# A change to a kernel

A Trainium2 kernel in raw Bass. Each change is traced through the code before it is run; then its result is given, and at the end why.

## The inputs

From the reference program:

~~~python
D_MODEL = 1024
BATCH = 1
SEQ = 1024
DEPTH = 2
DEC_BATCH = 8
DEC_SEQ = 4
PAST_LEN = 1024
PAGE_SIZE = 128
MIX_WIDTH = D_MODEL
HEAD_DIM = 64
RET_HEADS = 4
RET_V = MIX_WIDTH // 4 // RET_HEADS
RET_QK = RET_V // 2
RET_THETA = 10000.0
HG_HEADS = 4
HG_V = MIX_WIDTH // 4 // HG_HEADS
HG_K = HG_V
SWA_HD = HEAD_DIM
SWA_HEADS = (MIX_WIDTH // 2) // SWA_HD
SWA_KV = 2
SWA_GROUP = SWA_HEADS // SWA_KV
WINDOW = 128
SWA_BUF = WINDOW
ROT_DIM = SWA_HD // 4
ROPE_THETA = 500000.0
CHUNK = 128
D_FF = 4 * D_MODEL
ALPHA = (2.0 * DEPTH) ** 0.25
BETA = (8.0 * DEPTH) ** -0.25
LN_EPS = 1e-5
RMS_EPS = 1e-6
IN_SPLITS = (RET_HEADS * RET_QK, RET_HEADS * RET_QK, RET_HEADS * RET_V, RET_HEADS * RET_V,
             HG_HEADS * HG_K, HG_HEADS * HG_K, HG_HEADS * HG_V, HG_HEADS * HG_V,
             SWA_HEADS * SWA_HD, SWA_KV * SWA_HD, SWA_KV * SWA_HD)
V_PARTS = (2, 6, 10)
IN_COLS = sum(IN_SPLITS)
kernel_name = 'hymba_retention_hgrn2_swa_deepnorm_step'
def setup_inputs(seed: int = 0) -> dict:
    key = jax.random.key(seed)
    ks = jax.random.split(key, 20)
    nrm = jax.random.normal
    col_scale = jnp.concatenate([jnp.full((c,), BETA if i in V_PARTS else 1.0, jnp.float32)
                                 for i, c in enumerate(IN_SPLITS)])
    return {
        'x_prompt': nrm(ks[0], (BATCH, SEQ, D_MODEL), jnp.float32),
        'x_sample': nrm(ks[1], (DEC_BATCH, DEC_SEQ, D_MODEL), jnp.float32),
        'state_ret': 0.5 * nrm(ks[2], (DEPTH, DEC_BATCH, RET_HEADS, RET_QK, RET_V), jnp.float32),
        'state_hgrn': 0.5 * nrm(ks[3], (DEPTH, DEC_BATCH, HG_HEADS, HG_K, HG_V), jnp.float32),
        'cache_swa_k': nrm(ks[4], (DEPTH, DEC_BATCH, SWA_BUF, SWA_KV, SWA_HD), jnp.float32),
        'cache_swa_v': nrm(ks[5], (DEPTH, DEC_BATCH, SWA_BUF, SWA_KV, SWA_HD), jnp.float32),
        'w_in': nrm(ks[6], (DEPTH, D_MODEL, IN_COLS), jnp.float32) * (D_MODEL ** -0.5) * col_scale,
        'w_out': nrm(ks[7], (DEPTH, MIX_WIDTH, D_MODEL), jnp.float32) * (MIX_WIDTH ** -0.5) * BETA,
        'swa_sinks': 0.5 * nrm(ks[8], (DEPTH, SWA_HEADS), jnp.float32),
        'hg_lb_raw': 0.1 * nrm(ks[9], (DEPTH, HG_HEADS * HG_K), jnp.float32),
        'hg_norm_w': 1.0 + 0.1 * nrm(ks[10], (DEPTH, HG_V), jnp.float32),
        'ln_mix_g': 1.0 + 0.1 * nrm(ks[11], (DEPTH, D_MODEL), jnp.float32),
        'ln_mix_b': 0.1 * nrm(ks[12], (DEPTH, D_MODEL), jnp.float32),
        'w_up': nrm(ks[13], (DEPTH, D_MODEL, D_FF), jnp.float32) * (D_MODEL ** -0.5),
        'w_down': nrm(ks[14], (DEPTH, D_FF, D_MODEL), jnp.float32) * (D_FF ** -0.5) * BETA,
        'ln_ffn_g': 1.0 + 0.1 * nrm(ks[15], (DEPTH, D_MODEL), jnp.float32),
        'ln_ffn_b': 0.1 * nrm(ks[16], (DEPTH, D_MODEL), jnp.float32),
    }
def setup_inputs(seed=0):
    import zlib
    import numpy as np
    out = dict(_drawn_inputs(seed))
    spreads = {}
    factors = {'swa_sinks': 125.339, 'hg_norm_w': 3.218}
    for name, (base, spread) in spreads.items():
        noise = np.random.default_rng([zlib.crc32(name.encode()), seed]).standard_normal(out[name].shape)
        drawn = base * np.exp(spread * noise) if base else spread * noise
        out[name] = __import__('jax').numpy.asarray(drawn.astype(out[name].dtype))
    for name, factor in factors.items():
        out[name] = (out[name] * factor).astype(out[name].dtype)
    return out
~~~

## The kernel

This version passes the check below. Parts that the changes do not touch are left out, as marked.

~~~python
from contextlib import ExitStack
from typing import NamedTuple
import numpy as np
import concourse.bass as bass
from concourse import mybir
F32 = mybir.dt.float32
F32R = mybir.dt.float32r
I32 = mybir.dt.int32
ALU = mybir.AluOpType
ACT = mybir.ActivationFunctionType
AX = mybir.AxisListType.X
P = 128
DM = 1024
KT = DM // P
DEPTH = 2
SEQ = 1024
NB, NL = 8, 4
ROWS_S = NB * NL
TOK = SEQ + ROWS_S
CHUNKS = SEQ // P
TILES = CHUNKS + 1
COLS = 2560
# ... lines 23 to 25 left out
FBLOCK = 256
# ... lines 27 to 32 left out
EARLY = 5
GROUP_B = 256
GROUPS_B = COLS // GROUP_B
LATE = TILES - EARLY
UNITS_B = LATE * GROUPS_B
RQ, RK, RG, HQ, HF, HGT, SQ, SK, SV = 0, 128, 256, 512, 768, 1024, 1280, 1792, 1920
RV, HI = 0, 256
# ... lines 40 to 51 left out
LG = [float(np.log1p(-(2.0 ** (-5.0 - h)))) for h in range(4)]
CONST = {}
# ... lines 54 to 60 stand in the diff
def shape_constants():
    p = np.arange(P)
    t = np.arange(P)
    c = np.zeros((P, NCONST), np.float32)
    def put(name, value):
        a, w = CONST[name]
        c[:, a:a + w] = np.asarray(value, np.float64).reshape(P, w)
# ... lines 68 to 85 left out
    put("kdec", np.exp((P - 1 - p)[:, None] * lg[None]) * 32 ** -0.5)
    put("kdecs", np.exp((NL - 1 - p % NL)[:, None] * lg[None]) * 32 ** -0.5)
    put("run", np.ones((P, 1)))
    put("runs", np.broadcast_to(t % NL != 0, (P, P)))
# ... lines 90 to 95 stand in the diff
        lo = blk * 2 * half
        m = (p[:, None] >= lo[None]) & (p[:, None] < lo[None] + half)
        lev[:, 0, i] = m
        lev[:, 1, i] = m if half < NL else 0
# ... lines 100 to 109 left out
class Steps:
    def __init__(self, sem, names):
        self.sem, self.names, self.next = sem, names.split(), 0
    def step(self, name):
        assert self.names[self.next] == name, (self.names[self.next], name)
        self.next = (self.next + 1) % len(self.names)
        return self.sem
    def at(self, name, n):
        return n * len(self.names) + (self.names.index(name) + 2)
    def before(self, n):
        return n * len(self.names) + 1
class Chunk(NamedTuple):
# ... lines 122 to 127 left out
    prompt: bool
UNITS = [(0, 0, 0), (0, 1, 0), (1, 0, 0), (1, 1, 0), (0, 0, 1), (0, 1, 1), (1, 0, 1), (1, 1, 1),
# ... lines 130 to 143 stand in the diff
def units_at(step, place):
    if (step, place) not in PLACES:
        return range(0), range(0)
    keys = list(PLACES)
# ... lines 148 to 152 left out
def build(nc, A):
    ctx = ExitStack()
    with ctx:
        where = [16512]
        def place(name, shape, dt, at):
            n = 4
            for s in shape[1:]:
                n *= s
            assert at + n <= 229344, (name, at + n)
            return nc.alloc_sbuf_tensor_at(name, shape, dt, offset=at), at + n
# ... lines 163 to 170 left out
        def sem(name):
            return ctx.enter_context(nc.semaphore(name))
# ... lines 173 to 195 left out
        u_raw, _ = place("u_raw", [P, KT, TOK], F32, X0 - 4 * KT * TOK)
# ... lines 197 to 203 left out
        def cst(name):
            a, w = CONST[name]
            return const[:, a - P:a - P + w]
# ... lines 207 to 209 left out
        acc_a, _ = place("acc_a", [P, KT, 512], F32, D0)
        acc_b, _ = place("acc_b", [P, KT, TOK - 512], F32, X0 + 103552)
# ... lines 212 to 214 left out
        wd_raw, _ = place("wd_raw", [P, 2, DM], F32, X0)
        wd_hi, _ = place("wd_hi", [P, 2, DM], F32R, X0 + 8192)
        wd_lo, _ = place("wd_lo", [P, 2, DM], F32R, X0 + 16384)
        wu_raw, _ = place("wu_raw", [P, KT, FBLOCK], F32, X0 + 24576)
        wu_hi, _ = place("wu_hi", [P, KT, FBLOCK], F32R, X0 + 32768)
        wu_lo, _ = place("wu_lo", [P, KT, FBLOCK], F32R, X0 + 40960)
        wu1_raw, _ = place("wu1_raw", [P, KT, FBLOCK], F32, X0)
        wu1_hi, _ = place("wu1_hi", [P, KT, FBLOCK], F32R, X0 + 8192)
        wu1_lo, _ = place("wu1_lo", [P, KT, FBLOCK], F32R, X0 + 16384)
        wdl_hi, _ = place("wdl_hi", [P, 2, DM], F32R, X0 + 32768)
        wdl_lo, _ = place("wdl_lo", [P, 2, DM], F32R, X0 + 40960)
        at = X0 + 49152
# ... lines 227 to 231 left out
        at = D0 + 16384
# ... lines 233 to 259 left out
        at = D0 + 16384
# ... lines 261 to 272 left out
        hv = [hv0, sb("hv1", [P, 512])]
# ... lines 274 to 287 left out
        g_eb = [sb(f"g_eb{i}", [P, 2, P]) for i in range(2)]
        g_qe = sb("g_qe", [P, 2, P])
        g_ka = sb("g_ka", [P, 2, P])
        g_kt = sb("g_kt", [P, 2, P])
# ... lines 292 to 297 left out
        hg_a = sb("hg_a", [P, 4, P])
        r_kT = sb("r_kT", [P, P])
        r_qx_at = sb.here[0]
        r_qx = sb("r_qx", [P, 4, P])
        rms_sq, _ = place("rms_sq", [P, 8, 64], F32, r_qx_at)
        r_qi = [sb(f"r_qi{i}", [P, P]) for i in range(2)]
        r_a = sb("r_a", [P, 4, P])
        r_kd = [sb(f"r_kd{i}", [P, 4, 32]) for i in range(2)]
        s_qT = sb("s_qT", [P, 4, P])
        s_kT = sb("s_kT", [P, 2, P])
        s_v = sb("s_v", [P, 2, P])
        st_r = sb("st_r", [P, 256])
        st_h = sb("st_h", [P, 2, P])
# ... lines 311 to 313 left out
        sk = sb("sk", [P, 8])
# ... lines 315 to 320 left out
        gate = [gate0, sb("gate1", [P, 2, 256])]
# ... lines 322 to 325 left out
        cat_h = sb("cat_h", [P, 512])
# ... lines 327 to 330 left out
        s0_r, at = place("s0_r", [P, NB, 64], F32, hb1_at)
        s0_h, at = place("s0_h", [P, 2, NB, 64], F32, at)
        spT, at = place("spT", [P, 2, P], F32, at)
        spN, at = place("spN", [P, 2, P], F32, at)
        assert at <= hv1_at
        ksm, _ = place("ksm", [P, 2, NB, P], F32, lev_at)
        sb = region(p0)
        ck = sb("ck", [P, NB, P])
        kdm, _ = place("kdm", [P, NB, P], F32, p0)
        qm_r, _ = place("qm_r", [P, 4, NB, ROWS_S], F32, sb.here[0])
        cv = sb("cv", [P, NB, P])
        qm_h, _ = place("qm_h", [P, 2, 2, NB, ROWS_S], F32, sb.here[0])
# ... lines 343 to 348 stand in the diff
        par_in = sem("par_in")
        phase_end = sem("phase_end")
        lbd = Steps(sem("bound_dve"), "max sub0 sub1 sum inv p0 p1 cum lb0 lb1")
        lba = Steps(sem("bound_act"), "exp")
        zd = Steps(sem("layer_dve"), "lb omlb kT r h lr")
        x0_in = [sem(f"x0_in{t}") for t in range(TILES)]
# ... lines 355 to 382 left out
        out_free = sem("out_free")
# ... lines 384 to 411 left out
        mpe = Steps(sem("heads_pe"), "kt lev1 lev0 o st")
        hd = Steps(sem("heads_dve"), "kt diag a " + " ".join(f"c{i}" for i in LEVEL_ORDER))
        md = Steps(sem("merge_dve"), "ss ms n0 n1 rstd sr rh")
        ma = Steps(sem("merge_act"), "sq ln r")
        cpe = Steps(sem("cat_pe"), "T")
# ... lines 417 to 420 left out
        wa = Steps(sem("window_act"), "e0 e1 e4 e5 skA e2 e3 e6 e7 skB n0 n1 n4 n5 n2 n3 n6 n7 TA TB0 TB hi")
# ... lines 422 to 430 stand in the diff
        s0_in = sem("s0_in")
# ... lines 432 to 442 left out
        def chunk_at(l, t):
            if not 0 <= t < TILES:
                return None
            return prompt_chunk(l, t // 2, t % 2) if t < CHUNKS else decode_chunk(l)
        def decode_chunk(l):
            return Chunk(n=l * TILES + CHUNKS, w=(l + 1) * CHUNKS, p=0, t=CHUNKS, rows=ROWS_S, loads=(l + 1) * 5,
                         prompt=False)
# ... lines 450 to 478 left out
        def _(sp):
            def load_wi(l, G):
# ... lines 481 to 484 left out
                to = u_raw[:, :, wi_first] if l and not G else wi_raw[:]
# ... lines 486 to 604 left out
            def mix(l):
# ... lines 606 to 611 left out
                def next_v(t):
                    sp.wait_ge(mpe.sem, mpe.at("st", first + t - 2))
                    load_v(t, t % 2, tile_rows(t))
                def dense(s, place):
                    late, out = units_at(s, place)
                    for v in late:
                        store_late(l, v)
                        if v % LATE == LATE - 1 and v // LATE + 2 < GROUPS_B:
                            load_late(l, v // LATE + 2)
                    for unit in out:
                        load_wo(l, unit + 2)
# ... lines 623 to 627 left out
                def late_rows():
                    for n in range(UNITS_B * (l + 1) - 3, UNITS_B * (l + 1)):
                        sp.wait_ge(l_stored[n % 3], late_stored(n))
# ... lines 631 to 641 stand in the diff
                    if s == 5:
# ... lines 643 to 654 stand in the diff
                    sp.dma_start(A["p_swa_k"][bass.ds(l, 1), :, :], rot_k[:, :, :]).then_inc(kv_out, 16)
                    sp.dma_start(A["p_swa_v"][bass.ds(l, 1), :, :], s_v[:, 1, :]).then_inc(kv_out, 16)
                    sp.wait_ge(gg.sem, gg.at("s1", n7))
                    sp.dma_start(s0_r[:], A["state_ret"][bass.ds(l, 1)].rearrange("l b h k v -> (h k) (l b) v"))\
                      .then_inc(s0_in, 16)
                    for pr in range(2):
                        sp.dma_start(s0_h[:, pr, :, :], A["state_hgrn"][bass.ds(l, 1), :, 2 * pr:2 * pr + 2, :, :]
                                     .rearrange("l b j k v -> (j k) (l b) v")).then_inc(s0_in, 16)
# ... lines 663 to 673 left out
                for h in range(4):
                    pr, j = h // 2, h % 2
# ... lines 676 to 774 left out
        def _(pe):
            def transpose(out, in_, rows):
                return nc.tensor.transpose(out, in_, ident[0:rows, 0:rows])
# ... lines 778 to 875 left out
            def mix(l):
# ... lines 877 to 880 left out
                        pe.wait_ge(md.sem, md.at("rh", h.n))
# ... lines 882 to 909 left out
                        pe.wait_ge(da.sem, da.at("o1", l))
                        pe.wait_ge(dd.sem, dd.at("o1", l))
# ... lines 912 to 941 left out
                            pe.wait_ge(hd.sem, hd.at("c0", h.n))
# ... lines 943 to 968 left out
                    pe.wait_ge(da.sem, da.at("ck", l))
# ... lines 970 to 978 left out
                def heads_out(c, f):
# ... lines 980 to 984 left out
                    if c.prompt:
                        pe.wait_ge(sdv.sem, sdv.before(c.w))
                        pe.wait_ge(zd.sem, zd.at("h", l))
                        nc.tensor.matmul(ps[:, 0, 0:256], r_qi[c.p][:], st_r[:], start=True, stop=False)
# ... lines 989 to 1015 stand in the diff
                    if f and f.prompt:
# ... lines 1017 to 1043 stand in the diff
                        pe.wait_ge(wd.sem, wd.at("h7", c.w))
                    else:
# ... lines 1046 to 1064 left out
                def decode_window(c):
                    pe.wait_ge(dd.sem, dd.at("p1", l))
                    for r in range(2):
                        transpose(ps[:, 4, r * P:(r + 1) * P], s_prob[:, r, 0:WIN], P)
                    for r in range(2):
                        last = transpose(ps[0:ROWS_S, 4, (2 + r) * P:(3 + r) * P], s_prob[:, r, WIN:WIN + ROWS_S], P)
                    last.then_inc(dpe.step("T"), 1)
# ... lines 1072 to 1083 stand in the diff
                    pe.wait_ge(md.sem, md.at("rh", c.n))
                    if f and f.prompt:
# ... lines 1086 to 1090 left out
                    last.then_inc(cpe.step("T"), 1)
                def dense(step, place):
                    late, out = units_at(step, place)
                    for v in late:
                        late_unit(l, v)
                    for unit in out:
                        out_unit(l, unit, unit, slice(0, 512))
# ... lines 1098 to 1293 left out
        def _(act):
# ... lines 1295 to 1300 left out
                act.wait_ge(spe.sem, spe.at("T", t))
# ... lines 1302 to 1317 left out
                    act.wait_ge(spe.sem, spe.at("T", split_no(l, which, t - 2)))
# ... lines 1319 to 1322 left out
                act.wait_ge(spe.sem, spe.at("T", split_no(l, which, t)))
# ... lines 1324 to 1341 left out
            def split_late(l, G):
                act.wait_ge(wl_in[G % 2], 16 * (GROUPS_B // 2 * l + G // 2 + 1))
                if G >= 2:
                    act.wait_ge(late_ready, UNITS_B * l + LATE * (G - 1))
                elif G == 0:
                    act.wait_ge(wi_lo_done, GROUPS * (l + 1))
                else:
                    for i in range(EARLY * GROUPS * (l + 1) - NHO, EARLY * GROUPS * (l + 1)):
                        act.wait_ge(h_stored[i % NHO], stored(l, i))
                copy(wl_hi[G % 2][:], wl_raw[G % 2][:]).then_inc(wl_hi_done, 1)
# ... lines 1352 to 1358 left out
            def project(l):
# ... lines 1360 to 1365 left out
                for G in range(GROUPS):
                    for t in range(EARLY):
# ... lines 1368 to 1389 left out
                        if G == GROUPS - 1 and t == 2:
                            split_late(l, 0)
# ... lines 1392 to 1398 stand in the diff
                    nc.scalar.activation(g_r[:], g_e[:], ACT.Ln, bias=1.0).then_inc(gh.step("l"), 1)
                    act.wait_ge(gh.sem, gh.at("l", c.n))
                    nc.scalar.activation(g_r[:], g_r[:], ACT.Exp, scale=-1.0).then_inc(gh.step("r"), 1)
                    act.wait_ge(hpe.sem, hpe.at("h", c.n))
# ... lines 1403 to 1408 stand in the diff
                    nc.scalar.activation(gate[c.p][:], gate[c.p][:], ACT.Exp, scale=-1.0).then_inc(gh.step("eg"), 1)
                    act.wait_ge(gh.sem, gh.at("eg", c.n))
                    nc.scalar.activation(gate[c.p][:], gate[c.p][:], ACT.Ln, bias=1.0).then_inc(gh.step("lg"), 1)
                    act.wait_ge(gh.sem, gh.at("lg", c.n))
                    nc.scalar.activation(gate[c.p][:], gate[c.p][:], ACT.Exp, scale=-1.0).then_inc(gh.step("rg"), 1)
                def front_copies(c):
                    act.wait_ge(tpe.sem, tpe.at("r", c.n))
                    act.wait_ge(rd.sem, rd.at("qi", c.n))
                    copy(r_kT[:], ps[:, 1, P:2 * P]).then_inc(ga.step("kTr"), 1)
                    copy(s_kT[:, c.p, :], ps[:, 1, 2 * P:3 * P]).then_inc(ga.step("kTs"), 1)
                    act.wait_ge(tpe.sem, tpe.at("q", c.n))
                    copy(s_qT[:], ps[:, 2, :].rearrange("p (a b) -> p a b", a=4)).then_inc(ga.step("qT"), 1)
                def front_sum(c):
                    act.wait_ge(gd.sem, gd.at("b1", c.n))
                    nc.scalar.activation(g_eb[c.p][:], g_b[:], ACT.Exp).then_inc(ga.step("eb"), 1)
                def front_levels(c):
                    act.wait_ge(gd.sem, gd.at("al6", c.n))
                    nc.scalar.activation(lev_x[:], lev_x[:], ACT.Exp).then_inc(ga.step("E"), 1)
# ... lines 1427 to 1432 stand in the diff
                def heads_root(c):
                    rows = c.rows
                    act.wait_ge(md.sem, md.at("ms", c.n))
# ... lines 1436 to 1438 left out
                def window_exps(c, wave):
                    act.wait_ge(wd.sem, wd.at(f"sk{wave}", c.w))
# ... lines 1441 to 1460 left out
                    act.wait_ge(dpe.sem, dpe.at("ckT", l))
                    copy(ckT[:], both(ps[:, 4:6, :])).then_inc(da.step("ck"), 1)
                def decode_exps(c):
                    act.wait_ge(dd.sem, dd.at("sk", l))
                    for r in range(2):
                        nc.scalar.activation(s_prob[:, r, :], s_prob[:, r, :], ACT.Exp, bias=nm[:, r:r + 1], scale=0.125,
                                             accum_out=ssum[:, r:r + 1]).then_inc(da.step(f"e{r}"), 1)
                    nc.scalar.activation(esk[:, 0:2], sk[:, 0:2], ACT.Exp).then_inc(da.step("sk"), 1)
                def decode_window(c):
                    rows = c.rows
                    act.wait_ge(dpe.sem, dpe.at("T", l))
# ... lines 1472 to 1481 stand in the diff
                    act.wait_ge(cpe.sem, cpe.at("T", c.n))
                    copy(u_hi[:, 0:4, c.t * P:c.t * P + c.rows], ps[:, 3, :].rearrange("p (k c) -> p k c", c=P)[:, :, 0:c.rows])\
                        .then_inc(ca.step("hi"), 1)
                def dense(step, place):
# ... lines 1486 to 1493 stand in the diff
                def mix_step(step):
                    g, f, h = chunk_at(l, step + 1), chunk_at(l, step), chunk_at(l, step - 1)
# ... lines 1496 to 1511 left out
                    if f and f.prompt:
                        window_exps(f, "B")
                        window_norm(f, "A")
                        window_norm(f, "B")
# ... lines 1516 to 1522 stand in the diff
                        decode_exps(f)
# ... lines 1524 to 1538 stand in the diff
            def split_wo(l, s):
# ... lines 1540 to 1546 left out
                copy(wo_hi[q][:], wo_raw(s)[:]).then_inc(wo_hi_done, 1)
# ... lines 1548 to 1670 left out
        def _(dve):
# ... lines 1672 to 1688 left out
                dve.wait_ge(lba.sem, lba.at("exp", 0))
# ... lines 1690 to 1711 left out
                dve.wait_ge(npe.sem, npe.at("T", n))
# ... lines 1713 to 1774 left out
            def mix(l):
# ... lines 1776 to 1778 left out
                v.tensor_scalar(omlb[:], lb[:], -1.0, 1.0, ALU.mult, ALU.add).then_inc(zd.step("omlb"), 1)
# ... lines 1780 to 1786 stand in the diff
                    dve.wait_ge(gh.sem, gh.at("r", c.n))
                    v.tensor_tensor(g_e[:], g_e[:], g_r[:], ALU.mult).then_inc(gc.step("s"), 1)
                    dve.wait_ge(gc.sem, gc.at("s", c.n))
                    dve.wait_ge(gp.sem, gp.before(c.n))
                    for j in range(2):
                        v.tensor_scalar(g_k[:, j, :], g_e[:, j, :], omlb[:, j:j + 1], None, ALU.mult)\
                            .then_inc(gc.step(f"k{j}"), 1)
# ... lines 1794 to 1799 stand in the diff
                        v.tensor_scalar(gate[c.p][:, j, :], hb[c.p][:, at:at + 256], -80.0, None, ALU.max)\
                            .then_inc(gc.step(f"c{j}"), 1)
                def split_late(G):
                    dve.wait_ge(wl_hi_done, GROUPS_B * l + G + 1)
                    v.tensor_tensor(wl_lo[G % 2][:], wl_raw[G % 2][:], wl_hi[G % 2][:], ALU.subtract)\
                        .then_inc(wl_lo_done[True], 1)
# ... lines 1806 to 1834 left out
                def front_levels(c):
# ... lines 1836 to 1850 left out
                    for i, half in enumerate(HALVES):
                        gb = g_b[:, :, :].rearrange("p a (k w) -> p (a k) w", w=2 * half)
                        to = lev_x[:, i, :, :].rearrange("p a (k w) -> p (a k) w", w=2 * half)
# ... lines 1854 to 1909 left out
                    v.tensor_tensor(sk[:, 0:2], sink, m[:, 0:2], ALU.subtract).then_inc(dd.step("sk"), 1)
                def front_silu(c):
                    x, to = hb[c.p], gate[c.p]
# ... lines 1913 to 1915 left out
                def heads_moments(c):
# ... lines 1917 to 1920 left out
                    v.tensor_scalar(rms_v[0:rows], rms[0:rows], 1.0 / 64, RMS_EPS, ALU.mult, ALU.add)\
                        .then_inc(md.step("ms"), 1)
# ... lines 1923 to 1926 left out
                def heads_merge(c):
                    rows = c.rows
                    dve.wait_ge(md.sem, md.at("rstd", c.n))
                    dve.wait_ge(rv.sem, rv.at("sw", c.n))
# ... lines 1931 to 1968 stand in the diff
                    dve.wait_ge(dd.sem, dd.at("den", l))
                    v.reciprocal(rden[:, 0:2], den[:, 0:2]).then_inc(dd.step("rden"), 1)
                    dve.wait_ge(dd.sem, dd.at("rden", l))
                    for r in range(2):
                        v.tensor_scalar(s_prob[:, r, :], s_prob[:, r, :], rden[:, r:r + 1], None, ALU.mult)\
                            .then_inc(dd.step(f"p{r}"), 1)
                    dve.wait_ge(dpe.sem, dpe.at("T", l))
                    v.tensor_copy(spT[:], ps[:, 4, 0:256].rearrange("p (a b) -> p a b", a=2)).then_inc(dd.step("T"), 1)
# ... lines 1977 to 1983 stand in the diff
                            .then_inc(dd.step(f"o{kv}"), 1)
                def window_low(c):
                    dve.wait_ge(wa.sem, wa.at("hi", c.w))
                    tok = slice(c.t * P, c.t * P + P)
# ... lines 1988 to 1994 left out
                def mix_step(step):
# ... lines 1996 to 2006 left out
                    if f:
                        front_levels(f)
                        if f.prompt:
                            front_masks(f, "A")
                        front_ret(f, h)
# ... lines 2012 to 2017 stand in the diff
                        front_masks(f, "B")
                        if step == 0:
                            split_late(3)
# ... lines 2021 to 2023 left out
                    if f and f.prompt:
                        window_sums(f, "B")
                    if h:
# ... lines 2027 to 2040 stand in the diff
                for step in range(TILES + 1):
                    mix_step(step)
# ... lines 2043 to 2080 left out
            def collect_last(l, part, d0, d1):
                w, at = 256 if part < 4 else 288, 256 * max(part - 1, 0)
                for d in range(d0, d1):
                    n = last_no(l, part, d)
                    dve.wait_ge(down_ready, n + 1)
                    to = acc(d, at, at + w)
# ... lines 2087 to 2282 left out
                        pool.wait_ge(rv.sem, rv.at("kd", n))
# ... lines 2284 to 2317 left out
            def split_late(l, G):
                pool.wait_ge(wl_hi_done, GROUPS_B * l + G + 1)
                g_.tensor_tensor(wl_lo[G % 2][:], wl_raw[G % 2][:], wl_hi[G % 2][:], ALU.subtract)\
                  .then_inc(wl_lo_done[G in LOW_DVE], 1)
# ... lines 2322 to 2384 left out
~~~

## The check

Each version is built for the chip and then run in the instruction-level simulator with its race detector on. The run must end, and the outputs must be finite and agree with the reference within bounds. A version can fail by a data race, a semaphore race, a deadlock, NaN or inf, wrong values, a read of memory that it has not written, or a refusal by the build. The simulator fills memory that was never written with NaN and refuses most reads of bytes that still belong to an earlier tile. The race detector takes semaphore waits and drains, with what follows from them, as order. Queue order serves between TensorE's matmuls and transposes, except in the row-tile case below; on another engine it does not order a compute instruction's write after an earlier compute instruction's read, whatever the distance. It also counts as data races, when nothing orders them, two engines on one PSUM bank and 32-partition quadrant, reads included; two matmuls from different row tiles of one tiling mode into one bank and quadrant; and two Pool instructions in which different Q7 cores both read or both write the same 16 partitions, the cores being counted from each operand's start partition. A wait on an engine's compute instruction covers its earlier compute instructions. Most reads of SBUF or PSUM bytes last written under another tensor's name are refused, padding included.

## Change 1, to the kernel above

~~~diff
--- before.py
+++ after.py
@@ -54,7 +54,7 @@
 _at = 0
 for _name, _w in (("ident", 128), ("sel", 2), ("band", 128), ("smask", 320), ("dec", 512), ("decs", 128),
                   ("inter", 128), ("inters", 128), ("kdec", 4), ("kdecs", 4), ("run", 1), ("runs", 128),
-                  ("bm", 256), ("tb", 8), ("hmask", 4)):
+                  ("bm", 256), ("tb", 8), ("hmask", 4), ("sum4", 32)):
     CONST[_name] = (_at, _w)
     _at += _w
 NCONST = _at
@@ -90,6 +90,7 @@
     put("bm", np.broadcast_to((np.arange(ROWS_S)[None] // NL == np.arange(NB)[:, None])[None], (P, NB, ROWS_S)))
     put("tb", p[:, None] // NL == np.arange(NB)[None])
     put("hmask", p[:, None] // 32 == np.arange(4)[None])
+    put("sum4", p[:, None] % 32 == np.arange(32)[None])
     lev = np.zeros((P, 2, NLEV, 64), np.int32)
     for i, half in enumerate(HALVES):
         blk, off = np.divmod(np.arange(64), half)
@@ -130,14 +131,15 @@
          (1, 0, 2), (1, 1, 2), (0, 0, 2), (0, 1, 2)]
 UNITS += [(b, f, c) for b in range(2, FBLOCKS) for f in range(2) for c in range(TCH)]
 UP_INDEX = {u: i for i, u in enumerate(UNITS)}
-PLACES = {(-1, "p"): 3, (-1, "q"): 2, (0, "a1"): 3, (0, "a2"): 2, (0, "b"): 1, (0, "c"): 1, (0, "d"): 2, (0, "e"): 1}
-PLACES |= {(s, x): n for s in (1, 2, 3) for x, n in (("a1", 2), ("a2", 2), ("b", 1), ("c", 1), ("d", 1))}
-PLACES |= {(4, "a1"): 2, (4, "a2"): 2}
+PLACES = {(-1, "p"): 3, (-1, "q"): 2, (0, "a1"): 3, (0, "a2"): 2, (0, "c"): 2, (0, "d"): 2, (0, "e"): 1}
+PLACES |= {(s, x): n for s in (1, 2, 3) for x, n in (("a1", 2), ("a2", 2), ("c", 2), ("d", 1))}
+PLACES |= {(4, "a1"): 2, (4, "c"): 2}
 PLACES |= {(s, x): 1 for s in (5, 6, 7) for x in ("a1", "c")}
 PLACES |= {(8, "a1"): 1, (8, "d"): 1}
 assert sum(PLACES.values()) == UNITS_B + KT
 LOW_BEFORE = {1: (4, 5), 2: (6, 7), 3: (8,)}
 LOW_AFTER = {3: (9,)}
+HIGH_AT = {LATE * (G - 1) + 1 - (G == 8): G for G in range(2, GROUPS_B)}
 LOW_DVE = (1, 2, 3)
 OUT_BEFORE = {5: 1, 6: 3, 7: 5, 8: 7}
 OUT_AFTER = {4: (0,), 5: (2,), 6: (4,), 7: (6,), 8: (8,)}
@@ -343,6 +345,7 @@
         ckT = sb("ckT", [P, NB, P])
         qxs = sb("qxs", [P, NB, 2, 4, NL])
         s_prob = sb("s_prob", [P, 2, WIN + ROWS_S])
+        parts, _ = place("parts", [P, 512], F32, r_qx_at)
         assert p1 <= mc0 and sb.here[0] <= mc0, (p1, sb.here[0], mc0)
         ps = ctx.enter_context(nc.psum_tensor("ps", [P, 8, 512], F32))
         const_in = sem("const_in")
@@ -422,9 +425,9 @@
         sdv = Steps(sem("state_dve"), "r0 r1 r2 r3 h0 h1 h2 h3")
         zp = Steps(sem("layer_pool"), "v")
         dp = Steps(sem("decode_pool"), "zh qh0 qh1 qh2 qh3 zr qr0 qr1 qr2 qr3 kd ks0 ks1")
-        dpe = Steps(sem("decode_pe"), "ckT s T o st_h")
+        dpe = Steps(sem("decode_pe"), "ckT s T w o parts st_r st_h")
         dd = Steps(sem("decode_dve"), "zx x0 x1 s mx m nm sk den rden p0 p1 T o0 o1 r0 r1 r2 r3 hm h0 h1 h2 h3")
-        da = Steps(sem("decode_act"), "ck e0 e1 sk T o0 o1")
+        da = Steps(sem("decode_act"), "ck e0 e1 sk T w o0 o1 parts")
         kv_out = sem("kv_out")
         state_out = sem("state_out")
         decode_out = sem("decode_out")
@@ -631,11 +634,15 @@
                     load_wo(l, 0)
                     load_wo(l, 1)
                 def step(s):
+                    if s == 7:
+                        last_rows()
                     dense(s, "a1")
                     if s == 4:
                         first_late_rows()
                     dense(s, "a2")
                     if s == 4:
+                        next_v(5)
+                        dense(s, "c")
                         late_rows()
                     if s != 3 and s + 2 < TILES:
                         next_h(s + 2)
@@ -643,12 +650,11 @@
                         for name, src in (("s_swa_k", "cache_swa_k"), ("s_swa_v", "cache_swa_v")):
                             sp.dma_start(A[name][bass.ds(l, 1), :, 0:WIN - NL, :],
                                          A[src][bass.ds(l, 1), :, NL:WIN, :]).then_inc(cache_out, 16)
-                    if s == 7:
-                        last_rows()
-                    if s and s + 1 < TILES:
+                    if s and s != 4 and s + 1 < TILES:
                         next_v(s + 1)
-                    for place in "bcde":
-                        dense(s, place)
+                    if s != 4:
+                        for place in "bcde":
+                            dense(s, place)
                 def last_rows():
                     sp.wait_ge(rp.sem, rp.at("kc", n7))
                     sp.wait_ge(rv.sem, rv.at("v", n7))
@@ -989,27 +995,20 @@
                     else:
                         pe.wait_ge(dp.sem, dp.at("qr3", l))
                         pe.wait_ge(s0_in, (l + 1) * 48)
+                        decode_heads_out(c)
+                        return
                     for h in range(4):
                         at = 64 * h
-                        if not c.prompt:
-                            for b in range(NB):
-                                nc.tensor.matmul(ps[0:rows, 0, at:at + 64], qm_r[:, h, b, :], s0_r[:, b, :],
-                                                 start=(b == 0), stop=False)
                         nc.tensor.matmul(ps[0:rows, 0, at:at + 64], r_a[0:rows, h, 0:rows],
-                                         x[0:rows, RV + at:RV + at + 64], start=False, stop=(h == 3 or not c.prompt))
+                                         x[0:rows, RV + at:RV + at + 64], start=False, stop=(h == 3))
                     for pr in range(2):
                         c0 = 256 + pr * P
-                        if c.prompt:
-                            nc.tensor.matmul(ps[:, 0, c0:c0 + P], g_qe[:, pr, :], st_h[:, pr, :], start=True, stop=False)
+                        nc.tensor.matmul(ps[:, 0, c0:c0 + P], g_qe[:, pr, :], st_h[:, pr, :], start=True, stop=False)
                         for j in range(2):
                             at = c0 + 64 * j
-                            if not c.prompt:
-                                for b in range(NB):
-                                    nc.tensor.matmul(ps[0:rows, 0, at:at + 64], qm_h[:, j, pr, b, :], s0_h[:, pr, b, :],
-                                                     start=(b == 0), stop=False)
                             last = nc.tensor.matmul(ps[0:rows, 0, at:at + 64], hg_a[0:rows, 2 * pr + j, 0:rows],
                                                     x[0:rows, HI + at - 256:HI + at - 192],
-                                                    start=False, stop=(j == 1 or not c.prompt))
+                                                    start=False, stop=(j == 1))
                     last.then_inc(mpe.step("o"), 1)
                     pe.wait_ge(rv.sem, rv.at("kd", c.n))
                     pe.wait_ge(hd.sem, hd.at("kt", c.n))
@@ -1017,27 +1016,53 @@
                         pe.wait_ge(ga.sem, ga.at("qT", f.n))
                     elif f:
                         pe.wait_ge(dd.sem, dd.at("x1", l))
-                    if c.prompt:
-                        nc.tensor.matmul(ps[:, 2, 0:256], r_kd[c.p][:, :, :].rearrange("p a b -> p (a b)"),
-                                         x[:, RV:RV + 256], start=True, stop=True)
-                        for pr in range(2):
-                            last = nc.tensor.matmul(ps[:, 2, 256 + pr * P:256 + (pr + 1) * P], g_kt[:, pr, :],
-                                                    x[:, HI + pr * P:HI + (pr + 1) * P], start=True, stop=True)
-                        last.then_inc(mpe.step("st"), 1)
-                    else:
-                        pe.wait_ge(dp.sem, dp.at("ks1", l))
-                        pe.wait_ge(out_free, 24 * l + KT)
+                    nc.tensor.matmul(ps[:, 2, 0:256], r_kd[c.p][:, :, :].rearrange("p a b -> p (a b)"),
+                                     x[:, RV:RV + 256], start=True, stop=True)
+                    for pr in range(2):
+                        last = nc.tensor.matmul(ps[:, 2, 256 + pr * P:256 + (pr + 1) * P], g_kt[:, pr, :],
+                                                x[:, HI + pr * P:HI + (pr + 1) * P], start=True, stop=True)
+                    last.then_inc(mpe.step("st"), 1)
+                def decode_heads_out(c):
+                    x, rows = hv[c.p], c.rows
+                    for h in range(4):
                         for b in range(NB):
-                            last = nc.tensor.matmul(ps[:, 4 + b // 2, (b % 2) * 256:(b % 2) * 256 + 256], kdm[0:rows, b, :],
-                                                    x[0:rows, RV:RV + 256], start=True, stop=True)
-                        last.then_inc(mpe.step("st"), 1)
-                        pe.wait_ge(dd.sem, dd.at("hm", l))
-                        for pr in range(2):
+                            r = slice(32 * (b % 4), 32 * (b % 4) + 32)
+                            nc.tensor.matmul(ps[r, 1, 64 * h:64 * h + 64], qm_r[:, h, b, :], s0_r[:, b, :],
+                                             start=(b < 4), stop=(b >= 4))
+                    for pr in range(2):
+                        for j in range(2):
+                            at = 256 + pr * P + 64 * j
                             for b in range(NB):
-                                last = nc.tensor.matmul(ps[:, 4 + 2 * pr + b // 4, (b % 4) * P:(b % 4) * P + P],
-                                                        ksm[0:rows, pr, b, :], x[0:rows, HI + pr * P:HI + (pr + 1) * P],
-                                                        start=True, stop=True)
-                        last.then_inc(dpe.step("st_h"), 1)
+                                r = slice(32 * (b % 4), 32 * (b % 4) + 32)
+                                last = nc.tensor.matmul(ps[r, 1, at:at + 64], qm_h[:, j, pr, b, :], s0_h[:, pr, b, :],
+                                                        start=(b < 4), stop=(b >= 4))
+                    last.then_inc(dpe.step("parts"), 1)
+                    pe.wait_ge(dp.sem, dp.at("kd", l))
+                    pe.wait_ge(out_free, 24 * l + KT)
+                    for b in range(NB):
+                        last = nc.tensor.matmul(ps[:, 4 + b // 2, (b % 2) * 256:(b % 2) * 256 + 256], kdm[0:rows, b, :],
+                                                x[0:rows, RV:RV + 256], start=True, stop=True)
+                    last.then_inc(dpe.step("st_r"), 1)
+                    pe.wait_ge(da.sem, da.at("parts", l))
+                    nc.tensor.matmul(ps[0:rows, 0, :], cst("sum4"), parts[:], start=True, stop=False)
+                    for h in range(4):
+                        at = 64 * h
+                        nc.tensor.matmul(ps[0:rows, 0, at:at + 64], r_a[0:rows, h, 0:rows],
+                                         x[0:rows, RV + at:RV + at + 64], start=False, stop=False)
+                    for h in range(4):
+                        at = 64 * h
+                        last = nc.tensor.matmul(ps[0:rows, 0, 256 + at:320 + at], hg_a[0:rows, h, 0:rows],
+                                                x[0:rows, HI + at:HI + at + 64], start=False, stop=(h == 3))
+                    last.then_inc(mpe.step("o"), 1)
+                    pe.wait_ge(dp.sem, dp.at("ks1", l))
+                    pe.wait_ge(dd.sem, dd.at("hm", l))
+                    for pr in range(2):
+                        for b in range(NB):
+                            last = nc.tensor.matmul(ps[:, 4 + 2 * pr + b // 4, (b % 4) * P:(b % 4) * P + P],
+                                                    ksm[0:rows, pr, b, :], x[0:rows, HI + pr * P:HI + (pr + 1) * P],
+                                                    start=True, stop=True)
+                    last.then_inc(dpe.step("st_h"), 1)
+                    pe.sem_inc(mpe.step("st"), 1)
                 def window_weights(c, h, wave):
                     pe.wait_ge(wa.sem, wa.at("n5" if wave == "A" else "n7", c.w))
                     if wave == "A":
@@ -1072,12 +1097,19 @@
                     pe.wait_ge(da.sem, da.at("T", l))
                     pe.wait_ge(dd.sem, dd.at("T", l))
                     pe.wait_ge(rv.sem, rv.at("v", c.n))
-                    for b in range(NB):
-                        r = slice(32 * (b % 4), 32 * (b % 4) + 32)
-                        nc.tensor.matmul(ps[:, 5, 32 * b:32 * b + 32], cv[:, b, :], spT[:, b // 4, r],
-                                         start=True, stop=False)
-                        last = nc.tensor.matmul(ps[:, 5, 32 * b:32 * b + 32], s_v[0:ROWS_S, 0, :],
-                                                spN[0:ROWS_S, b // 4, r], start=False, stop=True)
+                    for i in range(2):
+                        to = slice(P * i, P * i + P)
+                        for e in range(4):
+                            r = slice(32 * e, 32 * e + 32)
+                            nc.tensor.matmul(ps[r, 5, to], spT[:, i, r], cv[:, 4 * i + e, :], start=True, stop=False)
+                        for e in range(4):
+                            r = slice(32 * e, 32 * e + 32)
+                            last = nc.tensor.matmul(ps[r, 5, to], spN[0:ROWS_S, i, r], s_v[0:ROWS_S, 0, :],
+                                                    start=False, stop=True)
+                    last.then_inc(dpe.step("w"), 1)
+                    pe.wait_ge(da.sem, da.at("w", l))
+                    for i in range(2):
+                        last = transpose(ps[:, 4, i * P:(i + 1) * P], s_prob[:, i, 0:P], P)
                     last.then_inc(dpe.step("o"), 1)
                 def heads_transposed(c, f):
                     rows = c.rows
@@ -1392,7 +1424,7 @@
                     if G + 2 < GROUPS and not (l and G == 0):
                         split_wi(l, G + 2)
             def mix(l):
-                def gates(c):
+                def gates_sigmoid(c):
                     act.wait_ge(gc.sem, gc.at("clip", c.n))
                     nc.scalar.activation(g_e[:], g_e[:], ACT.Exp).then_inc(gh.step("e"), 1)
                     act.wait_ge(gh.sem, gh.at("e", c.n))
@@ -1403,6 +1435,7 @@
                     act.wait_ge(gp.sem, gp.before(c.n))
                     act.wait_ge(gc.sem, gc.at("clip", c.n))
                     copy(g_q[:], ps[:, 0, 256:512].rearrange("p (a b) -> p a b", a=2)).then_inc(gh.step("q"), 1)
+                def gates_log(c):
                     act.wait_ge(gc.sem, gc.at("f1", c.n))
                     nc.scalar.activation(g_r[:], g_r[:], ACT.Ln).then_inc(gh.step("f"), 1)
                     act.wait_ge(gc.sem, gc.at("c1", c.n))
@@ -1427,6 +1460,9 @@
                     nc.scalar.activation(g_ka[:], g_ka[:], ACT.Exp).then_inc(ga.step("ka"), 1)
                 def heads_square(c):
                     rows = c.rows
+                    if not c.prompt:
+                        act.wait_ge(dpe.sem, dpe.at("parts", l))
+                        copy(parts[:], ps[:, 1, :]).then_inc(da.step("parts"), 1)
                     act.wait_ge(mpe.sem, mpe.at("o", c.n))
                     nc.scalar.activation(rms_sq[0:rows], ps[0:rows, 0, :].rearrange("p (a b) -> p a b", a=8), ACT.Square)\
                         .then_inc(ma.step("sq"), 1)
@@ -1472,10 +1508,12 @@
                     act.wait_ge(dd.sem, dd.at("T", l))
                     copy(spN[0:rows, :, :], ps[0:rows, 4, 256:512].rearrange("p (a b) -> p a b", a=2))\
                         .then_inc(da.step("T"), 1)
+                    act.wait_ge(dpe.sem, dpe.at("w", l))
+                    copy(s_prob[:, :, 0:P], ps[:, 5, 0:256].rearrange("p (a b) -> p a b", a=2)).then_inc(da.step("w"), 1)
                     act.wait_ge(dpe.sem, dpe.at("o", l))
                     for kv in range(2):
                         d = slice(64 * kv, 64 * kv + 64)
-                        src = ps[d, 5, 0:256].rearrange("p (b kv g l) -> p kv g b l", b=NB, kv=2, g=4)[:, kv]
+                        src = ps[d, 4, 0:256].rearrange("p (b kv g l) -> p kv g b l", b=NB, kv=2, g=4)[:, kv]
                         copy(u_hi[d, 4:8, SEQ:TOK].rearrange("p g (b l) -> p g b l", b=NB), src)\
                             .then_inc(da.step(f"o{kv}"), 1)
                 def heads_high(c):
@@ -1486,8 +1524,8 @@
                     late, out = units_at(step, place)
                     for v in late:
                         store_late(l, v)
-                        if v % LATE == 1 and 2 <= v // LATE + 1 < GROUPS_B:
-                            split_late(l, v // LATE + 1)
+                        if v in HIGH_AT:
+                            split_late(l, HIGH_AT[v])
                     for unit in out:
                         split_wo(l, unit + 1)
                         collect_out(l, unit, unit, slice(0, 512))
@@ -1516,7 +1554,7 @@
                         dense(step, "c")
                         window_weights(f)
                         if g:
-                            gates(g)
+                            gates_sigmoid(g)
                         dense(step, "d")
                         window_high(f)
                     elif f:
@@ -1524,15 +1562,18 @@
                         dense(step, "d")
                         decode_window(f)
                     dense(step, "e")
+                    if h:
+                        heads_high(h)
+                    if f and f.prompt and g:
+                        gates_log(g)
                     if step == 4:
                         split_wo(l, 0)
                     if step == CHUNKS:
                         split_wo(l, KT + 1)
-                    if h:
-                        heads_high(h)
                 split_late(l, 1)
                 dense(-1, "p")
-                gates(chunk_at(l, 0))
+                gates_sigmoid(chunk_at(l, 0))
+                gates_log(chunk_at(l, 0))
                 dense(-1, "q")
                 for step in range(TILES + 1):
                     mix_step(step)
@@ -1780,7 +1821,7 @@
                 v.memset(s_kT[:, 1, :], 0.0).then_inc(zd.step("kT"), 1)
                 dve.wait_ge(zd.sem, zd.at("kT", l))
                 dve.wait_ge(par_in, (l + 1) * 96)
-                def gates(c, h):
+                def gates_sigmoid(c):
                     dve.wait_ge(hpe.sem, hpe.at("h", c.n))
                     v.tensor_scalar(g_e[:], ps[:, 0, 0:256].rearrange("p (a b) -> p a b", a=2), -1.0, 80.0,
                                     ALU.mult, ALU.min).then_inc(gc.step("clip"), 1)
@@ -1794,6 +1835,7 @@
                     for j in range(2):
                         v.scalar_tensor_tensor(out=g_r[:, j, :], in0=g_e[:, j, :], scalar=lb[:, j:j + 1], in1=g_r[:, j, :],
                                                op0=ALU.mult, op1=ALU.add).then_inc(gc.step(f"f{j}"), 1)
+                def gates_clip(c, h):
                     if h:
                         dve.wait_ge(md.sem, md.at("rh", h.n))
                     for j, at in enumerate((RG, HGT)):
@@ -1931,38 +1973,44 @@
                     both = gate[c.p][0:rows].rearrange("p a (h d) -> p (a h) d", h=4)
                     v.tensor_tensor(both, both, rms[0:rows].unsqueeze(2).broadcast_to([rows, 8, 64]), ALU.mult)\
                         .then_inc(md.step("sr"), 1)
+                    if c.prompt:
+                        heads_states(c)
+                    dve.wait_ge(md.sem, md.at("sr", c.n))
+                    v.tensor_tensor(cat_h[0:rows, :], ps[0:rows, 0, :], gate[c.p][0:rows]
+                                    .rearrange("p a b -> p (a b)"), ALU.mult).then_inc(md.step("rh"), 1)
+                def heads_states(c):
                     dve.wait_ge(mpe.sem, mpe.at("st", c.n))
                     for h in range(4):
                         d, e = slice(32 * h, 32 * h + 32), slice(64 * h, 64 * h + 64)
-                        if c.prompt:
-                            v.scalar_tensor_tensor(out=st_r[d, e], in0=st_r[d, e], scalar=float(np.exp(P * LG[h])),
-                                                   in1=ps[d, 2, e], op0=ALU.mult, op1=ALU.add).then_inc(sdv.step(f"r{h}"), 1)
-                        else:
-                            add = ps[d, 4:8, :].rearrange("p b (e c) -> p (b e) c", e=2)[:, :, e]
-                            v.scalar_tensor_tensor(out=s0_r[d], in0=s0_r[d], scalar=float(np.exp(NL * LG[h])),
-                                                   in1=add, op0=ALU.mult, op1=ALU.add).then_inc(dd.step(f"r{h}"), 1)
-                    if not c.prompt:
-                        last_b = g_eb[c.p][:, :, 0:ROWS_S].rearrange("p a (b l) -> p a b l", b=NB)[:, :, :, NL - 1:NL]
-                        v.tensor_tensor(s0_h[:], s0_h[:], last_b.broadcast_to([P, 2, NB, 64]), ALU.mult)\
-                            .then_inc(dd.step("hm"), 1)
-                        dve.wait_ge(dd.sem, dd.at("hm", l))
-                        dve.wait_ge(dpe.sem, dpe.at("st_h", l))
+                        v.scalar_tensor_tensor(out=st_r[d, e], in0=st_r[d, e], scalar=float(np.exp(P * LG[h])),
+                                               in1=ps[d, 2, e], op0=ALU.mult, op1=ALU.add).then_inc(sdv.step(f"r{h}"), 1)
                     for h in range(4):
                         pr, j = h // 2, h % 2
                         d = slice(64 * j, 64 * j + 64)
-                        if c.prompt:
-                            a = 256 + pr * P + 64 * j
-                            v.scalar_tensor_tensor(out=st_h[d, pr, d], in0=st_h[d, pr, d],
-                                                   scalar=g_eb[c.p][d, pr, P - 1:P],
-                                                   in1=ps[d, 2, a:a + 64], op0=ALU.mult, op1=ALU.add)\
-                                .then_inc(sdv.step(f"h{h}"), 1)
-                        else:
-                            add = ps[d, 4 + 2 * pr:6 + 2 * pr, :].rearrange("p b (e c) -> p (b e) c", e=4)[:, :, d]
-                            v.tensor_tensor(s0_h[d, pr], s0_h[d, pr], add, ALU.add)\
-                                .then_inc(dd.step(f"h{h}"), 1)
-                    dve.wait_ge(md.sem, md.at("sr", c.n))
-                    v.tensor_tensor(cat_h[0:rows, :], ps[0:rows, 0, :], gate[c.p][0:rows]
-                                    .rearrange("p a b -> p (a b)"), ALU.mult).then_inc(md.step("rh"), 1)
+                        a = 256 + pr * P + 64 * j
+                        v.scalar_tensor_tensor(out=st_h[d, pr, d], in0=st_h[d, pr, d],
+                                               scalar=g_eb[c.p][d, pr, P - 1:P],
+                                               in1=ps[d, 2, a:a + 64], op0=ALU.mult, op1=ALU.add)\
+                            .then_inc(sdv.step(f"h{h}"), 1)
+                def decode_states_r(c):
+                    dve.wait_ge(dpe.sem, dpe.at("st_r", l))
+                    for h in range(4):
+                        d, e = slice(32 * h, 32 * h + 32), slice(64 * h, 64 * h + 64)
+                        add = ps[d, 4:8, :].rearrange("p b (e c) -> p (b e) c", e=2)[:, :, e]
+                        v.scalar_tensor_tensor(out=s0_r[d], in0=s0_r[d], scalar=float(np.exp(NL * LG[h])),
+                                               in1=add, op0=ALU.mult, op1=ALU.add).then_inc(dd.step(f"r{h}"), 1)
+                    last_b = g_eb[c.p][:, :, 0:ROWS_S].rearrange("p a (b l) -> p a b l", b=NB)[:, :, :, NL - 1:NL]
+                    v.tensor_tensor(s0_h[:], s0_h[:], last_b.broadcast_to([P, 2, NB, 64]), ALU.mult)\
+                        .then_inc(dd.step("hm"), 1)
+                def decode_states_h(c):
+                    dve.wait_ge(dd.sem, dd.at("hm", l))
+                    dve.wait_ge(dpe.sem, dpe.at("st_h", l))
+                    for h in range(4):
+                        pr, j = h // 2, h % 2
+                        d = slice(64 * j, 64 * j + 64)
+                        add = ps[d, 4 + 2 * pr:6 + 2 * pr, :].rearrange("p b (e c) -> p (b e) c", e=4)[:, :, d]
+                        v.tensor_tensor(s0_h[d, pr], s0_h[d, pr], add, ALU.add)\
+                            .then_inc(dd.step(f"h{h}"), 1)
                 def decode_window(c):
                     dve.wait_ge(da.sem, da.at("sk", l))
                     v.tensor_tensor(den[:, 0:2], ssum[:, 0:2], esk[:, 0:2], ALU.add).then_inc(dd.step("den"), 1)
@@ -1977,7 +2025,7 @@
                     for kv in range(2):
                         d = slice(64 * kv, 64 * kv + 64)
                         dve.wait_ge(da.sem, da.at(f"o{kv}", l))
-                        src = ps[d, 5, 0:256].rearrange("p (b kv g l) -> p kv g b l", b=NB, kv=2, g=4)[:, kv]
+                        src = ps[d, 4, 0:256].rearrange("p (b kv g l) -> p kv g b l", b=NB, kv=2, g=4)[:, kv]
                         tok = (d, slice(4, 8), slice(SEQ, TOK))
                         v.tensor_tensor(u_lo[tok].rearrange("p g (b l) -> p g b l", b=NB), src,
                                         u_hi[tok].rearrange("p g (b l) -> p g b l", b=NB), ALU.subtract)\
@@ -2012,6 +2060,8 @@
                     if f and not f.prompt:
                         decode_queries(f)
                         decode_masks(f)
+                    if h and not h.prompt:
+                        decode_states_r(h)
                     if h:
                         heads_moments(h)
                     if f and f.prompt:
@@ -2027,14 +2077,19 @@
                         heads_merge(h)
                     if f and f.prompt:
                         if g:
-                            gates(g, h)
+                            gates_sigmoid(g)
                         window_low(f)
+                        if g:
+                            gates_clip(g, h)
                     elif f:
                         decode_window(f)
+                    if h and not h.prompt:
+                        decode_states_h(h)
                     if h:
                         heads_low(h)
                 split_late(1)
-                gates(chunk_at(l, 0), None)
+                gates_sigmoid(chunk_at(l, 0))
+                gates_clip(chunk_at(l, 0), None)
                 v.memset(st_r[:], 0.0).then_inc(zd.step("r"), 1)
                 v.memset(st_h[:], 0.0).then_inc(zd.step("h"), 1)
                 v.memset(lev_r[:], 0.0).then_inc(zd.step("lr"), 1)
~~~

### Trace

1. The hunks in order.
 - Constant `sum4`, 32 columns, is added and filled with `p % 32 == col`.
 - `PLACES` drops "b" and folds it into "c"; step 4 uses "a1" and "c". `HIGH_AT` is new.
 - `parts` [P,512] F32 is placed at `r_qx_at`.
 - `dpe` gains w, parts, st_r; `da` gains w, parts.
 - SP: `last_rows` moves to the front of step 7; step 4 does `next_v(5)` and "c" before `late_rows`.
 - PE: `decode_heads_out` (banks 1, 4-7, 0) replaces the decode branches; the decode window uses bank 5, then transposes into bank 4.
 - ACT: `gates` is split in two; the `parts` copy, the `s_prob` copy and bank 4 reads are new; `heads_high` moves ahead of `gates_log`.
 - DVE: `gates` is split; `heads_states`, `decode_states_r` and `decode_states_h` are split out; the output read moves to bank 4.

2. Place counts. New: 5 at -1; step 0 has 3+2+2+2+1 = 10; steps 1-3 have 7 each = 21; step 4 has 4; steps 5-7 have 6; step 8 has 2. The total is 48 = `UNITS_B` 40 + 8, so the assert holds, and late units end exactly at (4,"c").

3. `HIGH_AT` gives 5:2, 9:3, 13:4, 17:5, 21:6, 25:7, 28:8, 33:9. Only G=8 moves, from v=29 to v=28. Can it read an unloaded buffer or overwrite a live one? `split_late(l, 8)` waits `late_ready >= 40l + 28`, so units 0..27, including group 6 on the same slot, are finished. SP issues `load_late(8)` after v=27, and `wl_in` is waited. v=28 falls at (2,"d"), ahead of Pool's `LOW_BEFORE` at step 3. G=9 is split at (3,"c"), and unit 36 is at (4,"a1"). This closes.

4. SP step 4. The last units 38 and 39 are stored in "c"; `late_rows` waits for 37..39 after that. `next_v(5)` waits `mpe.at("st")` of chunk 3, which PE issues in step 4 from data loaded earlier. Store slots are mod 3: 38 needs 35 stored, 39 needs 36 stored, both already issued by SP. `split_wo(l, 0)` on ACT comes after its "c". No cycle appears.

5. SP step 7. Does `last_rows` ahead of `load_wo(6)` block something it waits for? Out unit 4 at (7,"a1") uses weights loaded at (6,"a1"). ACT first needs weight 6 at (7,"c"), in `split_wo(l, unit + 1)`. `last_rows` waits on front work of chunk 7 (`kc`, `v`, `s1`). The `front_silu` call site is left out; as a front step it goes with work that precedes ACT's "c". No printed line makes it depend on that place.

6. Decode heads in bank 1. Do the flags lose a partial sum? For h=0, b=0..3 write quadrants 0..3 at columns 0:64 with start, then b=4..7 add in the same quadrants. At h=1 the start clears the bank's bits, not data, in each quadrant; h=0 is already complete. The last trip, pr=1 and j=1, ends at column 512. All 128 partitions × 512 columns are written. Operands are [128,32] and [128,64], with output partitions 0/32/64/96: legal column tiles, one row tile.

7. `parts` is copied from bank 1 after `dpe` parts, and the sum matmul waits `da` parts. `sum4` is [128,32] and adds partitions q, 32+q, 64+q and 96+q, that is all batches, into row q. It starts bank 0 over 512 columns; r_a and hg_a then add without start, K=32 at row 0. The numbers agree with the former per-batch accumulation.

8. Aliasing at `r_qx_at`. `parts` is 2048 bytes, like `r_qx` and `rms_sq`. Could an earlier reader still be active? DVE's read of chunk 7's `rms_sq` comes before its `rh`, which PE waits for in `heads_transposed` in step 8. Afterwards `rms_sq` is written by ACT only after `mpe` o, which follows the sum matmul's read. It is written before being read, under its own name. PE finished with `r_qx` before `parts`. This closes; which earlier readers of bank 1 are waited for rests partly on omitted PE lines, although r_a and hg_a must be complete for these matmuls.

9. State halves. `st_r` fills banks 4..7 after `dp` kd and `out_free`. DVE `decode_states_r` waits st_r; that also covers PE's reads of `s0_r` and `s0_h`. `hm` follows r0..r3, and PE waits `hm` before the second fill of banks 4..7. DVE then waits st_h. The `dd` order r0..r3, hm, h0..h3 matches. Circular wait? DVE needs st_r, issued before PE waits on ACT's `parts`, which needs nothing that DVE issues after its wait for st_r. ACT then waits o. No cycle.

10. The early return removes waits on rv kd and hd kt. `kdm` and `ksm` come from Pool and are covered by dp kd and ks1; Pool's printed wait on `rv.at("kd", n)` carries the former.

11. `pe.sem_inc(mpe.step("st"))` is not attached to a matmul. The Trainium skill's PSUM page says an increment by a sequencer instruction is no completion signal. Can it meet ACT's wait on o early? If it ran ahead, two increments would compete at that threshold. Between them stand the ks1 and hm waits and 16 matmuls, none proving o complete. Consumers no longer use the decode's st for data: DVE uses st_r and st_h. The check counts an engine's earlier instructions as covered, and whether this increment is queued behind the matmuls is not printed. This stays an exposure, not a shown failure.

12. Decode window. For i=0, e=0..3 write `ps[32e:32e+32, 5, 0:128]` with start, then spN adds with K=32, also at row 0. i=1 uses columns 128:256 after i=0 is complete. ACT waits w and copies into `s_prob[:, :, 0:128]`; PE's earlier reads of `s_prob` precede w. The transposes give column 128i+32e+q = 32b+q, the layout the later rearrange expects. Bank 4's readers were awaited through `da` T and `dd` T. ACT o1 and DVE o0 use different quadrants. `cv` is read before o, so the overlapping `qm_r` is not endangered by the new order.

13. Gates split. DVE: sigmoid steps, `window_low`, then `gates_clip` after md rh; the gc order is kept. ACT: sigmoid, `window_high`, `heads_high`, then log, which waits f1 and c1. `heads_high` waits cpe T, which needs rh, and DVE issues rh before its gates. `window_low` needs `wa` hi, issued before ACT's log. No cycle; the slot of `gate[g.p]`, shared with h, is protected by rh.

14. Weighing. Values, flags and aliases close. The riskiest new access is `parts` over `r_qx`/`rms_sq`, closed by `dpe` parts, `da` parts and the step 8 `rh` wait. The loose `sem_inc` is the remaining doubt, possibly a semaphore race. The forecast is a pass.

Verdict before the run: it passes the check (chance of passing: 69 in 100).

### Result

The version failed with a semaphore race.

~~~text
SemaphoreRace: PE (I-4916) increments semaphore 184:heads_pe from 45 to 46 and is not ordered after Activation (I-21293)'s wait for it >= 45, which can be met by PE (I-4897) (incremented it to 45) and also by this update: on hardware the wait may pass after either.
~~~

## Trying a fix

Step 11 found this fault. `heads_pe` is `mpe`: 45 is `o` of decode chunk 8, the wait `heads_square` makes; 46 is the bare `pe.sem_inc` for `st`. It needs order after PE's `o` increment; waiting on `st_h` supplies that and proves the last reads complete.

~~~diff
--- before.py
+++ after.py
@@ -1063,4 +1063,5 @@
                                                     start=True, stop=True)
                     last.then_inc(dpe.step("st_h"), 1)
+                    pe.wait_ge(dpe.sem, dpe.at("st_h", l))
                     pe.sem_inc(mpe.step("st"), 1)
                 def window_weights(c, h, wave):
~~~

The `st_h` increment sits on PE's last matmul, so a wait for it covers the earlier `o` matmul, and 46 follows 45 in both layers. The wait depends on nothing beyond matmuls already issued, so it adds no cycle; semaphore counts and memory stay as they were. The remaining risk is a second fault behind this stop, in bank or alias ordering that rests on left-out lines. Chance of passing: 85 in 100.

The patched version passed the check.

The run confirms that the race is gone and that no other fault stopped the check; the patched version was not run on a chip. The wait cures the fault. The forecast's "46 follows 45 in both layers" is false for the second layer, where n = 17 gives 90 and 91.

## Why change 1 failed

An increment that a wait did not count is safe when it is ordered after that wait or after the increments that the wait counted. The bare `pe.sem_inc(mpe.step("st"), 1)` was ordered after neither. Before the change, `last.then_inc(mpe.step("st"), 1)` rode on a matmul, and the Trainium skill's PSUM page says that matmuls complete in program order.

A chip is exposed too (not run). The page says a sequencer increment can fire while matmuls are in flight. ACT could then square bank 0 unfinished, with a possible `PSUM_COLLISION`.

The trace in hindsight. Step 11 reached the place and let it go. It saw that the waits and 16 matmuls do not prove "o" complete. It then set against this "The check counts an engine's earlier instructions as covered", and settled on "an exposure, not a shown failure". That rule speaks of a wait on an engine's compute instruction, and no wait before the bare increment covered the `o` matmul: `hm` reaches back only to `st_r`, which is issued before it.

Its remark that consumers no longer use the decode's "st" for data missed the point, since the extra count harms the wait on "o". Step 14 named the doubt but ranked `parts` above it and forecast a pass. Step 8 rests its `rms_sq` alias on the same wait for "o", which the bare increment could meet, so that alias did not close either.

Step 10 closed the dropped `rv` kd wait on `pool.wait_ge(rv.sem, rv.at("kd", n))` without knowing that n, and never followed the dropped `hd` kt wait. The patched version drops both waits as well, and the check accepted it.

To carry over. When a change replaces a matmul's `then_inc` with a bare `sem_inc` on a semaphore whose earlier counts still have waiters, check that something orders the bare increment after those waits, or proves the earlier counted matmuls complete before it; queue position behind matmuls does neither.
